# A change to a kernel

A Trainium2 kernel in raw Bass. Each change is traced through the code before it is run; then its result is given, and at the end why.

## The inputs

From the reference program:

~~~python
D_MODEL = 2048
BATCH = 1
SEQ = 256
DEPTH = 2
D_MIX = D_MODEL
EPS = 1e-6
SWA_HEAD_DIM = 64
SWA_HEADS = D_MIX // 2 // SWA_HEAD_DIM
SWA_KV_HEADS = 4
SWA_GROUP = SWA_HEADS // SWA_KV_HEADS
SWA_WIDTH = SWA_HEADS * SWA_HEAD_DIM
SWA_KV_WIDTH = SWA_KV_HEADS * SWA_HEAD_DIM
WINDOW = 128
ROT_DIM = SWA_HEAD_DIM // 4
ROPE_THETA = 500000.0
SG_WIDTH = D_MIX // 4
SG_GROUPS = 8
SG_GROUP_DIM = SG_WIDTH // SG_GROUPS
SG_CHUNK = 128
GLA_HEADS = 4
GLA_WIDTH = D_MIX // 4
GLA_DV = GLA_WIDTH // GLA_HEADS
GLA_DK = GLA_DV // 2
GLA_KEY_WIDTH = GLA_HEADS * GLA_DK
GLA_GATE_RANK = 16
GLA_GATE_TAU = 16.0
GLA_CHUNK = 64
IN_SIZES = (SWA_WIDTH, SWA_KV_WIDTH, SWA_KV_WIDTH,
            SG_WIDTH, SG_WIDTH,
            GLA_KEY_WIDTH, GLA_KEY_WIDTH, GLA_WIDTH,
            GLA_GATE_RANK,
            D_MIX)
IN_PROJ_WIDTH = SWA_WIDTH + 2 * SWA_KV_WIDTH + 2 * SG_WIDTH + 2 * GLA_KEY_WIDTH + GLA_WIDTH + GLA_GATE_RANK + D_MIX
CHUNK = 64
Q_BLOCK = 128
HA = 8
HB = 4
def setup_inputs(seed=0):
    out = dict(first_inputs(seed))
    for name, value in second_inputs(seed + 1).items():
        if name != "x":
            out[name + "_2"] = value
    return out
def setup_inputs(seed=0):
    import zlib
    import numpy as np
    out = dict(_drawn_inputs(seed))
    spreads = {}
    factors = {'swa_sinks': 7.861,
     'sg_ln_g': 6.328,
     'sg_ln_b': 8.0,
     'gla_b_gate': 3.141,
     'gla_norm_g': 2.973,
     'attn_norm_2': 3.655,
     'q_a_norm_2': 8.0,
     'kv_a_norm_2': 8.0,
     'lambda_q1_2': 7.929,
     'lambda_q2_2': 3.064,
     'lambda_k2_2': 3.648,
     'diff_subln_2': 5.616,
     'rel_bias_2': 7.268,
     'final_norm_2': 2.797}
    for name, (base, spread) in spreads.items():
        noise = np.random.default_rng([zlib.crc32(name.encode()), seed]).standard_normal(out[name].shape)
        drawn = base * np.exp(spread * noise) if base else spread * noise
        out[name] = __import__('jax').numpy.asarray(drawn.astype(out[name].dtype))
    for name, factor in factors.items():
        out[name] = (out[name] * factor).astype(out[name].dtype)
    return out
~~~

## The kernel

This version passes the check below. Parts that the changes do not touch are left out, as marked.

~~~python
from contextlib import ExitStack
import math
import numpy as np
import concourse.bass as bass
from concourse import mybir
F32 = mybir.dt.float32
F32R = mybir.dt.float32r
I32 = mybir.dt.int32
ACT = mybir.ActivationFunctionType
ALU = mybir.AluOpType
AX = mybir.AxisListType
P = 128
TOK = 2
D = 2048
KC = D // P
# ... lines 16 to 22 left out
GROUP = 1024
COLS = 512
# ... lines 25 to 31 left out
LEVELS = 7
# ... lines 33 to 36 left out
DFF = 4 * D
# ... lines 38 to 86 left out
class Tally:
# ... lines 88 to 92 left out
    def so_far(self, sem):
        return self.n.get(sem.name, 0)
QUARTERS = 4
QC = KC // QUARTERS
def weight_products():
    for q in range(QUARTERS):
        yield f"in{'abcd'[q]}0", "w_in", 0, q * QC, QC, 0, C_Z, C_Z // 8
    yield "z0", "w_in", 0, 0, KC, C_Z, D, COLS
    yield "out0", "w_out", 0, 0, KC, 0, D, COLS
# ... lines 102 to 104 left out
    yield "z1", "w_in", 1, 0, KC, C_Z, D, COLS
    yield "out1", "w_out", 1, 0, KC, 0, D, COLS
    tile = W2 // 8
    for l in range(DEPTH):
# ... lines 109 to 113 left out
        for name, k0, cnt in (("oa", 0, 8), ("ob", 8, 4), ("oc", 12, 4)):
            yield f"{name}{l}", "w_o_2", l, k0, cnt, 0, D, COLS
        for h in range(2):
            yield f"up{l}{h}", "w_up_2", l, 0, KC, h * UPC, UPC, COLS
            yield f"down{l}{h}", "w_down_2", l, h * UPC // P, UPC // P, 0, D, COLS
def per_group(width):
    return max(1, GROUP // width)
def group_major(w, k0, chunks, col0, ncols, width):
    per, tiles = per_group(width), ncols // width
    v = w[k0 * P:(k0 + chunks) * P, col0:col0 + ncols].reshape(chunks, P, tiles, width)
    return np.concatenate([v[k:k + per].transpose(2, 1, 0, 3).reshape(tiles, -1) for k in range(0, chunks, per)], axis=1)
class Job:
    def __init__(self, name, w, chunks, ncols, width, lhs, col0=0, lhs0=0, evac="act", swept=False,
                 pinned=False, tail=0):
        self.name, self.w, self.chunks, self.width, self.lhs = name, w, chunks, width, lhs
        self.kind = name.rstrip("01")
        self.layer = int(name[len(self.kind)])
        self.tiles = ncols // width
        self.col0, self.lhs0, self.evac, self.swept, self.pinned = col0, lhs0, evac, swept, pinned
        self.turns = self.tiles - pinned
        self.tail = tail
        per = per_group(width)
        self.groups = [(k, min(per, chunks - k)) for k in range(0, chunks, per)]
    def steps(self):
        tiles, groups = range(self.tiles), range(len(self.groups))
        return [(i, j) for j in groups for i in tiles] if self.swept else [(i, j) for i in tiles for j in groups]
    def in_tail(self, i, j):
        return i == self.tiles - 1 and j >= len(self.groups) - self.tail
def build(nc, io):
    ctx = ExitStack()
    with ctx:
# ... lines 145 to 179 left out
        x = sb("x", [P, TOK, D])
# ... lines 181 to 183 left out
        raw = sb("raw", [P, RAW_SLOTS, GROUP])
        w_lo = at("w_lo", [P, RAW_SLOTS, GROUP], F32R, cursor[0] - 4 * RAW_SLOTS * GROUP)
        def blocks(ring, slot, cnt, width):
            return ring[:, slot, 0:cnt * width].rearrange("p (c n) -> p c n", n=width)
        w_hi = sb("w_hi", [P, SPLIT_SLOTS, GROUP], F32R)
# ... lines 189 to 200 left out
        c_row = A1("c_row", [P, 2, GROUP])
# ... lines 202 to 224 left out
        xn = proj[:, :, C_Z:C_Z + D]
        gp = [proj[:, i // 2, D + i % 2 * COLS:D + (i % 2 + 1) * COLS] for i in range(4)]
# ... lines 227 to 262 left out
        frow = A3("frow", [P, D])
        fx = A3("fx", [P, TOK, D])
# ... lines 265 to 268 left out
        ps = ctx.enter_context(nc.psum_tensor("ps", [P, 8, COLS], F32))
# ... lines 270 to 272 left out
        class S:
# ... lines 274 to 283 left out
            group_multiplied = sem("group_multiplied")
            act_evacuated = sem("act_evacuated")
            dve_evacuated = sem("dve_evacuated")
# ... lines 287 to 295 left out
            squares_ready = sem("squares_ready")
            var_ready = sem("var_ready")
            rstd_ready = sem("rstd_ready")
# ... lines 299 to 309 left out
            first_token = sem("first_token")
            last_added = sem("last_added")
            y_ready = sem("y_ready")
            x_ready = sem("x_ready")
# ... lines 314 to 323 left out
            out_squared = sem("out_squared")
            out_scaled = sem("out_scaled")
# ... lines 326 to 334 left out
        jobs = {}
# ... lines 336 to 342 left out
        def mod_group(l, block, part):
            src = io["w_modT"][l, block * P:(block + 1) * P, part * GROUP:(part + 1) * GROUP]
            loads.append((src, GROUP))
# ... lines 346 to 349 left out
        def plan(*parts, mods=()):
            steps = []
            for job, times in parts:
                job.L, job.T = state["L"] + len(steps), state["T"]
                job.E = state[job.evac]
                n = job.tiles * len(job.groups)
# ... lines 356 to 358 left out
                jobs[job.name] = job
# ... lines 360 to 390 left out
        parts += [(product("z0", hT), [1, 1] + pace(13, 12) + pace(13, 17)),
                  (product("out0", hT, evac="dve", tail=1), pace(32, 30))]
        parts += [(product("in1", hT, swept=True), [0] + pace(22, 16)),
                  (product("rest1", hT), pace(16, 48)),
                  (product("z1", hT), pace(16, 32)),
                  (product("out1", hT, evac="dve", tail=TAIL), ())]
        cT = (cT_hi, cT_lo)
        for l in range(DEPTH):
            parts += [(job, ()) for job in (
# ... lines 400 to 402 left out
                *[job for h in range(2) for job in (
                    product(f"up{l}{h}", hT),
                    product(f"down{l}{h}", (uT_hi, uT_lo), evac="dve", tail=TAIL if l == DEPTH - 1 and h else 0))])]
# ... lines 406 to 412 left out
        def lead(name, *steps, first=0, at=lead_at):
            for b, L in enumerate(steps):
                at.setdefault(L, []).append((jobs[name], first + b))
        def after(name, *steps):
            return [jobs[name].L + k for k in steps]
# ... lines 418 to 449 left out
        class Walk:
# ... lines 451 to 457 left out
            def spread(self, first, last, mixer, slots):
                self.upto(first)
                for share in shares(slots):
                    self.upto(first + int((last - first) * share))
# ... lines 462 to 469 left out
        jobs_tailed = [job.name for job in order if job.tail]
        def tile_multiplied(job, i):
            return job.L + job.steps().index((i, len(job.groups) - 1)) + 1
# ... lines 473 to 515 left out
        def mla_scores(t, hs):
            n = slice(t * P, (t + 1) * P)
# ... lines 518 to 577 left out
        def mix1(l):
            return jobs["z0" if l == 0 else "rest1"].L + 2, jobs[f"z{l}"].L + 31, mix1_slots(l)
        def mix_mla(l):
            return jobs[f"rest2{l}"].L + 2, jobs[f"rest2{l}"].L + 28, [1] * (1 + mla.slots(l))
        def mix_dif(l):
            return jobs[f"rest2{l}"].L + 28, jobs[f"oa{l}"].L + 8, [1] * (dif.slots(l) + 2)
        def mix_chk(l):
            return jobs[f"oa{l}"].L + 8, jobs[f"ob{l}"].L + 5, [1] * (1 + chk.slots(l))
        def rstd_value(l, k):
            return 11 + 4 * l + k + 1
        def x_complete(eng, l, half):
            if half == 1:
                eng.wait_ge(S.dve_evacuated, jobs[f"oc{l}"].E + 4)
            elif l:
                eng.wait_ge(S.dve_evacuated, jobs[f"down{l - 1}1"].E + 4)
            else:
                eng.wait_ge(S.x_ready, 4 * DEPTH)
        @block.sync
        def _(sp):
# ... lines 597 to 600 left out
            for G, (src, size) in enumerate(loads):
                slot = G % RAW_SLOTS
                if G >= RAW_SLOTS:
                    before = G - RAW_SLOTS
                    if before in multiplied_of:
                        sp.wait_ge(S.group_multiplied, multiplied_of[before])
# ... lines 607 to 609 left out
            for t, c in ((0, slice(0, D)), (1, slice(FINAL, D))):
# ... lines 611 to 614 left out
        def _(pool):
            n = Tally()
            def rsqrt(cnt, at=0):
                pool.wait_ge(S.var_ready, n(S.var_ready))
                pool.tensor_tensor(stat[:, 8 + at:8 + at + cnt], stat[:, at:at + cnt], minus_half[:, 0:cnt], ALU.pow
                                   ).then_inc(S.rstd_ready, 1)
            pool.memset(minus_half[:], -0.5).then_inc(S.pool_step, 1)
            pool.wait_ge(S.pool_step, 1)
            pool.dma_start(stat[:, 32:34].bitcast(I32), io["positions"]).then_inc(S.positions_landed, 16)
            pool.memset(k1T[HD:P, :, 0], 0.0).then_inc(S.swa_padded, 1)
            pool.wait_ge(S.swa_padded, 1)
            pool.memset(k1T[0:HD, :, 1], 0.0).then_inc(S.swa_padded, 1)
            pool.wait_ge(S.swa_padded, 2)
            rsqrt(2)
            pool.wait_ge(S.group_multiplied, jobs["ind0"].L)
            for dst, src in ((cst[:, CONST_FIRST:], io["const"][:, CONST_FIRST:]), (cols2[:], io["cols2"]),
                             (sinks[:], io["swa_sinks"].partition_broadcast(P)),
                             (gnorm[:], io["gla_norm_g"].partition_broadcast(P)),
                             (gup[:], io["gla_w_gate_up"].rearrange("l r n -> r l n")),
                             (levels[:], io["levels"])):
                pool.dma_start(dst, src).then_inc(S.small_landed, 16)
            for l in range(DEPTH):
# ... lines 637 to 643 stand in the diff
                    pool.wait_ge(S.swa_padded, 2 * l + 2)
                pool.dma_start(sgln[:, 0], io["sg_ln_g"][l].partition_broadcast(P)).then_inc(S.norm_rows_landed, 16)
                pool.dma_start(sgln[:, 1], io["sg_ln_b"][l].partition_broadcast(P)).then_inc(S.norm_rows_landed, 16)
                if l == 0:
                    rsqrt(2)
                pool.wait_ge(S.neg_max_ready, len(swa.groups) * l + 1)
                pool.dma_start(sgwT[:], io["sg_wT"][l]).then_inc(S.rows_landed, 16)
                if l:
                    rsqrt(2)
# ... lines 653 to 660 stand in the diff
                pool.wait_ge(S.rope_padded, 2 * l + 1)
                pool.memset(krT[0:ROPE, 1], 0.0).then_inc(S.rope_padded, 1)
                pool.wait_ge(S.rope_padded, 2 * l + 2)
                pool.dma_start(lam4[:], io["lambdas"][l].partition_broadcast(P)).then_inc(S.rows_landed, 16)
                pool.dma_start(bias_d[:], io["diff_bias"].rearrange("p (h k) -> p h k", h=4)).then_inc(S.rows_landed, 16)
                rsqrt(2)
                rsqrt(4, 4)
                pool.wait_ge(S.mla_done, l + 1)
                pool.memset(kaT2[HD:P, :, 0], 0.0).then_inc(S.dif_padded, 1)
                pool.wait_ge(S.dif_padded, 2 * l + 1)
                pool.memset(kaT2[0:HD, :, 1], 0.0).then_inc(S.dif_padded, 1)
                pool.wait_ge(S.dif_padded, 2 * l + 2)
                pool.dma_start(bias_c[:], io["rel"][l]).then_inc(S.rows_landed, 16)
                pool.dma_start(subln[:], io["diff_subln_2"][l].partition_broadcast(P)).then_inc(S.rows_landed, 16)
                rsqrt(8)
                rsqrt(2)
            pool.wait_ge(S.group_multiplied, jobs["down11"].L)
            pool.dma_start(frow[:], io["final_norm_2"].partition_broadcast(P)).then_inc(S.rows_landed, 16)
            rsqrt(1, 0)
            rsqrt(1, 1)
        @block.scalar
        def _(act):
# ... lines 683 to 686 left out
            def hi(job, j, L):
                G = group_at[L]
                act.wait_ge(raw_landed[G % RAW_SLOTS], 16 * (G // RAW_SLOTS + 1))
                if L >= SPLIT_SLOTS:
                    act.wait_ge(S.group_multiplied, L - SPLIT_SLOTS + 1)
# ... lines 692 to 694 left out
            def evacuate(job, i):
                act.wait_ge(S.group_multiplied, tile_multiplied(job, i))
                kind, l = job.kind, job.layer
                if kind == "up":
                    h = int(job.name[-1])
                    if h == 0 and i == 0:
                        act.wait_ge(S.rstd_ready, rstd_value(l, 3))
                    done = 2 * job.tiles * (2 * l + h)
# ... lines 703 to 708 left out
                    act.wait_ge(S.act_evacuated, job.E + i + 1)
# ... lines 710 to 730 left out
                for t in range(TOK):
# ... lines 732 to 736 left out
                    elif kind == "uq":
                        if i == 0 and t == 0:
                            act.wait_ge(S.rstd_ready, rstd_value(l, 1))
                        dst, scale = qm[:, t, c:c + job.width], stat[:, 12 + t:13 + t]
                    elif kind == "ukv":
                        dst, scale = kv[:, t, c:c + job.width], stat[:, 14 + t:15 + t]
                    else:
                        if kind == "c2" and i == 0:
                            act.wait_ge(S.rstd_ready, rstd_value(l, 0))
# ... lines 746 to 749 left out
            def split_bank(dst, b, scale=None, bias=None, layer=None):
                act.wait_ge(S.act_bank_filled, n(S.act_bank_filled))
                if layer is not None:
                    act.wait_ge(S.hcol_ready, QUARTERS * layer + 2 * b // QC + 1)
# ... lines 754 to 756 left out
                src = ps[:, 6 + (n.so_far(S.act_bank_filled) - 1) % 2]
                if scale is None:
                    act.activation(hf[:, u % 2].rearrange("p c n -> p (c n)"), src, ACT.Copy).then_inc(S.act_bank_drained, 1)
                    act.wait_ge(S.act_bank_drained, n.so_far(S.act_bank_filled))
                else:
# ... lines 762 to 767 left out
                    act.wait_ge(S.act_step, n(S.act_step))
                    act.wait_ge(S.act_bank_drained, n.so_far(S.act_bank_filled))
                act.activation(dst[:, 2 * b:2 * b + 2].rearrange("p c n -> p (c n)"),
                               hf[:, u % 2].rearrange("p c n -> p (c n)"), ACT.Copy).then_inc(S.lhs_hi, 1)
            def square_sums(i, src, junk):
                for t in range(TOK):
                    square_sum(t, i, src, junk)
            def square_sum(t, i, src, junk):
                act.activation(junk, src[:, t, i * COLS:(i + 1) * COLS], ACT.Square,
                               accum_out=stat[:, 16 + 4 * t + i:17 + 4 * t + i]).then_inc(S.squares_ready, 1)
                act.wait_ge(S.squares_ready, n(S.squares_ready))
            def squares_of(job, i, junk):
                act.wait_ge(S.dve_evacuated, job.E + i + 1)
                square_sums(i, x, junk)
            def tail(job, t):
                if job.kind == "out":
# ... lines 784 to 796 stand in the diff
                    act.activation(q1T[:, 0:4].rearrange("p h n -> p (h n)"), x[:, t, half * GROUP:(half + 1) * GROUP],
                                   ACT.Square, accum_out=stat[:, 16 + 4 * t + half:17 + 4 * t + half]
                                   ).then_inc(S.squares_ready, 1)
                    act.wait_ge(S.squares_ready, n(S.squares_ready))
            def out_squares(job, i, tokens=range(TOK)):
                for t in tokens:
                    a = act.activation(probs[:, t, 0:COLS], ps[:, bank(job, i, t)], ACT.Square,
                                       accum_out=stat[:, 16 + 4 * t + i:17 + 4 * t + i])
                    a.then_inc(S.out_squared, 1)
                act.wait_ge(S.out_squared, n(S.out_squared, len(tokens)))
            def split(job, b):
                l = job.layer
                if job.kind in ("ina", "inb", "inc", "ind", "in"):
                    split_bank(hT_hi, b, hcol, mod[:, l], l)
                elif job.kind == "c2":
                    split_bank(hT_hi, b, cols2[:, l, 0:KC])
                elif job.kind == "uq":
                    split_bank(cT_hi, b, cols2[:, l, 32:36])
                elif job.kind == "up":
                    split_bank(hT_hi, b, cols2[:, l, KC:2 * KC])
                else:
                    split_bank(hT_hi, b)
            def wide():
                prev = None
# ... lines 821 to 827 stand in the diff
                    for group in splits[:1] if L else ():
                        hi(*group)
                    for turn in lead_at.get(L, ()):
# ... lines 831 to 836 stand in the diff
                        prev = None
                    if job.kind == "out" and i and j == 1:
                        act.wait_ge(S.group_multiplied, tile_multiplied(job, i - 1))
                        out_squares(job, i - 1)
                    if i and j == 3 and job.kind == "down" and job.name[-1] == "1":
                        squares_of(job, i - 1, junk_m[:])
                    if j == last:
                        prev = (job, i) if job.evac == "act" and not pinned(job, i) else None
                    yield
            def bank_copy(dst, width=COLS, scale=1.0):
                parts_copy([(0, dst.shape[0], dst)], width, scale)
            def parts_copy(parts, width=COLS, scale=1.0):
                act.wait_ge(S.act_bank_filled, n(S.act_bank_filled))
                b = 6 + (n.so_far(S.act_bank_filled) - 1) % 2
                for p0, p1, dst in parts:
                    src = ps[p0:p1, b, 0:width]
# ... lines 853 to 895 left out
            def mixers1(l):
                if l == 0:
                    d = jobs["ind0"]
                    act.wait_ge(S.group_multiplied, d.L + d.tiles * len(d.groups))
# ... lines 900 to 907 left out
                if l == 0:
                    act.wait_ge(S.dve_evacuated, d.E + 6)
# ... lines 910 to 928 left out
            act.wait_ge(S.const_landed, 48)
            act.activation(c_row[:], c_row[:], ACT.Silu).then_inc(S.c_ready, 1)
            act.wait_ge(S.tables, 1)
            act.activation(cs1[:].rearrange("p a t n -> p (a t n)"), cs1[:].rearrange("p a t n -> p (a t n)"), ACT.Sin
                           ).then_inc(S.ang_ready, 1)
            act.wait_ge(S.x_landed, 16)
            walk = Walk(wide())
            for l in range(DEPTH):
                walk.upto(jobs["in1"].L if l else 0)
                if l == 0:
                    for i in range(D // COLS):
                        square_sums(i, x, probs[:, 0, 0:COLS])
                    act.wait_ge(S.rstd_ready, 1)
                    for i in range(D // COLS):
                        for t in range(TOK):
# ... lines 944 to 951 stand in the diff
            act.wait_ge(S.small_landed, 16 * 6)
            for l in range(DEPTH):
                c2, oc_, up = (jobs[name] for name in (f"c2{l}", f"oc{l}", f"up{l}0"))
                walk.upto(c2.L + 2)
                if l == 0:
                    for i in range(D // COLS):
                        walk.upto(c2.L + 7 + i)
                        act.wait_ge(S.x_ready, 4 * (DEPTH - 1) + i + 1)
                        square_sums(i, x, probs2[:, 0])
                else:
                    squares_of(jobs[f"down{l - 1}1"], 3, probs2[:, 0])
                walk.upto(c2.L + 18)
                act.wait_ge(S.act_step, n.so_far(S.act_step))
                act.wait_ge(S.act_evacuated, c2.E + 2)
                for j, (t, c0, c1) in enumerate(((0, C_CQ2, C_CKV), (1, C_CQ2, C_CKV), (0, C_CKV, C_KR), (1, C_CKV, C_KR))):
                    act.activation(kv[:, 0, 0:c1 - c0], proj2[:, t, c0:c1], ACT.Square, accum_out=stat[:, 4 + j:5 + j]
                                   ).then_inc(S.squares_ready, 1)
                    act.wait_ge(S.squares_ready, n(S.squares_ready))
                first, last, slots = mix_mla(l)
                walk.spread(first, last, mla_steps(l), slots)
                first, last, slots = mix_dif(l)
                walk.spread(first, last, dif_steps(l), slots)
                first, last, slots = mix_chk(l)
                walk.spread(first, last, chk_steps(l), slots)
                for i in range(D // COLS):
# ... lines 977 to 980 left out
            act.wait_ge(S.rstd_ready, rstd_value(DEPTH, 1))
# ... lines 982 to 985 left out
        def _(dve):
# ... lines 987 to 996 left out
            def scaled_sum(job, i, t):
                return dve.tensor_tensor(out_sb[:, t, i * COLS:(i + 1) * COLS], ps[:, bank(job, i, t)], gp[i], ALU.mult)
            def update(t, k):
                return dve.scalar_tensor_tensor(out=x[:, t, k], in0=out_sb[:, t, k], scalar=stat[:, 8 + t:9 + t],
                                                in1=x[:, t, k], op0=ALU.mult, op1=ALU.add)
            def token_variance(t, parts=D // COLS):
                link(dve.tensor_reduce(stat[:, t:t + 1], stat[:, 16 + 4 * t:16 + 4 * t + parts], AX.X, ALU.add))
                variance([(t, t + 1, D)])
            def tail(job, t):
                i, l = job.tiles - 1, job.layer
                if t == 0:
                    dve.wait_ge(S.first_token, jobs_tailed.index(job.name) + 1)
                else:
                    dve.wait_ge(S.group_multiplied, job.L + job.tiles * len(job.groups))
                if job.kind == "out":
# ... lines 1012 to 1020 stand in the diff
                        scaled_sum(job, i, 1).then_inc(S.dve_evacuated, 1)
                        dve.wait_ge(S.dve_evacuated, job.E + i + 1)
                    else:
# ... lines 1024 to 1039 stand in the diff
                a = dve.tensor_tensor(x[:, t, k], x[:, t, k], ps[:, bank(job, i, t)], ALU.add)
                a.then_inc(S.last_added, 1)
                dve.wait_ge(S.last_added, t + 1)
                dve.wait_ge(S.rows_landed, 16 * (ROWS1 * DEPTH + ROWS2 * DEPTH + 1))
                dve.tensor_tensor(fx[:, t, k], x[:, t, k], frow[:, k], ALU.mult).then_inc(S.columns_ready, 1)
                dve.wait_ge(S.squares_ready, n(S.squares_ready, TOK * i + 1 if t == 0 else 1))
                token_variance(t)
                rstd()
# ... lines 1048 to 1053 stand in the diff
            def evacuate(job, i):
                dve.wait_ge(S.group_multiplied, tile_multiplied(job, i))
                if job.E + i:
                    dve.wait_ge(S.dve_evacuated, job.E + i)
                if job.kind == "out":
                    dve.wait_ge(S.out_squared, TOK * (job.layer * job.tiles + i + 1))
                    for t in range(TOK):
                        a = scaled_sum(job, i, t)
                    a.then_inc(S.dve_evacuated, 1)
                    return
                if job.kind in ("inb", "inc", "ind"):
                    if job.kind == "inb":
                        dve.wait_ge(S.act_evacuated, jobs["ina0"].E + i + 1)
                    v, b = proj[:, :, i * job.width:(i + 1) * job.width], bank(job, i, 0)
                    dve.tensor_tensor(v, v, ps[:, b:b + TOK, 0:job.width], ALU.add).then_inc(S.dve_evacuated, 1)
                    return
# ... lines 1070 to 1074 left out
                a.then_inc(S.dve_evacuated, 1)
# ... lines 1076 to 1099 left out
                    dve.wait_ge(S.group_read, G + 2)
                    quarter_columns(l, (block - KC) // QC)
            def quarter_columns(l, q):
                two = lambda v: v.rearrange("p (s k) -> p s k", s=2)[:, :, q * QC:(q + 1) * QC]
                m = two(mod[:, l, 0:2 * KC])
                a, b = (two(mod_part[:, l, 0:2 * KC, h]) for h in range(2))
                link(dve.tensor_tensor(m, a, b, ALU.add))
                link(dve.tensor_tensor(m, m, two(cols1[:, l, 16:16 + 2 * KC]), ALU.add))
                k = slice(q * QC, (q + 1) * QC)
                dve.scalar_tensor_tensor(out=hcol[:, k], in0=m[:, 1], scalar=1.0, in1=cols1[:, l, k],
                                         op0=ALU.add, op1=ALU.mult).then_inc(S.hcol_ready, 1)
            def y_part(l, k):
                at0, c, w = ((0, C_Q, 1024), (1024, C_SU, COLS), (1536, C_CV, COLS))[k]
                y = proj[:, :, C_Z + at0:C_Z + at0 + w]
                dve.wait_ge(S.act_evacuated, jobs[f"z{l}"].E + k + 2)
                dve.tensor_tensor(y, y, proj[:, :, c:c + w], ALU.mult).then_inc(S.y_ready, 1)
# ... lines 1116 to 1127 stand in the diff
                        lo(*group)
                    for turn in lead_at.get(L, ()):
                        split_bank(*turn)
                    for group in splits[1:]:
                        lo(*group)
                    if L in y_at:
                        y_part(*y_at[L])
                    last = len(job.groups) - 1
                    if prev and (j == min(2 if job.kind == "out" else 1, last) or job.swept):
                        evacuate(*prev)
                        prev = None
                    if job.kind == "up" and i and j == 7:
                        turned(i - 1)
                    if job.kind == "down" and i == 0 and j == 7:
                        turned(UPC // COLS - 1)
                    if j == last:
                        prev = (job, i) if job.evac == "dve" and not pinned(job, i) else None
                        if job.tail and i == job.tiles - 1:
# ... lines 1146 to 1149 left out
            def final_columns(i, t):
                dve.wait_ge(S.rows_landed, 16 * (ROWS1 * DEPTH + ROWS2 * DEPTH + 1))
                dve.wait_ge(S.dve_evacuated, jobs["down11"].E + i + 1)
                k = slice(i * COLS, (i + 1) * COLS)
                return dve.tensor_tensor(fx[:, t, k], x[:, t, k], frow[:, k], ALU.mult)
            def split_bank(job, b):
                dst_hi, dst_lo = job.lhs
                dve.wait_ge(S.lhs_hi, n(S.lhs_hi))
                u = n.so_far(S.lhs_hi) - 1
# ... lines 1159 to 1161 left out
            def turned(i):
                for half in range(2):
                    b = dve_bank()
                    k = slice(4 * i + 2 * half, 4 * i + 2 * half + 2)
# ... lines 1166 to 1169 left out
            def variance(parts):
# ... lines 1171 to 1174 left out
                v.then_inc(S.var_ready, 1)
                n(S.var_ready)
            def x_variance(parts=D // COLS):
                dve.wait_ge(S.squares_ready, n(S.squares_ready, TOK * parts))
                sum_tiles(parts)
            def sum_tiles(parts=D // COLS):
                link(dve.tensor_reduce(stat[:, 0:2], stat[:, 16:24].rearrange("p (t n) -> p t n", t=TOK)[:, :, 0:parts],
                                       AX.X, ALU.add))
                variance([(0, 2, D)])
            def rstd():
                dve.wait_ge(S.rstd_ready, n.so_far(S.var_ready))
            def rotate(heads_at, cos, sin, half, tmp, out_at=None):
                t1, t2 = heads_at(0, half), heads_at(half, 2 * half)
# ... lines 1188 to 1193 left out
                dve.tensor_tensor(out_at(0, half), a, b, ALU.subtract)
                return dve.tensor_tensor(out_at(half, 2 * half), c, d, ALU.add)
# ... lines 1196 to 1242 left out
            def rotation1(l):
                if l:
                    dve.wait_ge(S.act_evacuated, jobs[f"in{l}"].E + 3)
                else:
                    dve.wait_ge(S.dve_evacuated, jobs["ind0"].E + 3)
# ... lines 1248 to 1260 left out
            def spatial_norm(l):
                v = proj[:, :, C_SV:C_SV + COLS]
                if l:
                    dve.wait_ge(S.act_evacuated, jobs[f"rest{l}"].E + 3)
# ... lines 1265 to 1272 left out
                a.then_inc(S.var_ready, 1)
                n(S.var_ready)
                yield
                rstd()
# ... lines 1277 to 1287 left out
            def spatial(l):
# ... lines 1289 to 1299 left out
                for half in range(2):
                    b = dve_bank()
                    for j in range(4):
                        g = 4 * half + j
# ... lines 1304 to 1322 left out
            def scaled(lev):
                q, e, o = gq[:], glf[:, lev % 2], qlev[:, lev % 2]
                if lev <= LEVELS:
                    half = 2 ** lev // 2
                    q = q.rearrange("p v k (b n) -> p v (k b) n", n=2 * half)[:, :, :, half:]
                    o = o.rearrange("p v k (b n) -> p v (k b) n", n=half)
# ... lines 1329 to 1335 left out
            def consume(lev):
# ... lines 1337 to 1339 left out
                elif lev:
                    half = 2 ** lev // 2
                    b = dve_bank()
                    late = pairs[:, 0:2].rearrange("p t (h b n) -> p (t h) b n", h=GH, n=2 * half)[:, :, :, half:]
                    mask = levels[:, P + (lev - 1) * P // 2:P + lev * P // 2].rearrange("p (b n) -> p b n", n=half)
                    drained(dve.copy_predicated(late, mask.unsqueeze(1).broadcast_to([P, 2 * GH, P // 2 // half, half]),
                                                ps[:, b].rearrange("p (g b n) -> p g b n", g=2 * GH, n=half)))
# ... lines 1347 to 1352 left out
            def gla(l):
# ... lines 1354 to 1365 left out
                for kt in range(2):
                    for t in range(TOK):
                        s = slice(t * P, (t + 1) * P)
# ... lines 1369 to 1390 left out
                rstd()
# ... lines 1392 to 1407 left out
            def mla_steps(l):
# ... lines 1409 to 1411 left out
                dve.wait_ge(S.act_evacuated, jobs[f"ukv{l}"].E + 4)
# ... lines 1413 to 1427 left out
            def dif_steps(l, lam_init):
# ... lines 1429 to 1436 left out
                rstd()
# ... lines 1438 to 1450 left out
            link(dve.tensor_copy(stat[:, 34:36], stat[:, 32:34].bitcast(I32)))
            for t in range(TOK):
                link(dve.tensor_scalar(cs1[:, 1, t], K["inv_freq"], stat[:, 34 + t:35 + t], None, ALU.mult))
            ang, turn = cs1[:, 1].rearrange("p t n -> p (t n)"), turns[:]
            for part, quarter in ((0, 0.25), (1, 0.0)):
                r = cs1[:, part].rearrange("p t n -> p (t n)")
                link(dve.tensor_scalar(turn, ang, 1.0 / (2 * np.pi), quarter, ALU.mult, ALU.add))
                link(dve.tensor_scalar(turn, turn, ROUND, None, ALU.add))
                link(dve.tensor_scalar(turn, turn, ROUND, None, ALU.subtract))
                for j, c in enumerate(TWO_PI):
                    link(dve.scalar_tensor_tensor(out=r, in0=turn, scalar=-c, in1=ang if j == 0 else r,
                                                  op0=ALU.mult, op1=ALU.add))
                link(dve.tensor_scalar(r, r, float(np.pi / 2) if part == 0 else 0.0, None, ALU.add))
                a = dve.tensor_scalar(r, r, PI_BELOW, -PI_BELOW, ALU.min, ALU.max)
                if part == 0:
# ... lines 1466 to 1473 stand in the diff
                        a.then_inc(S.xn_ready, 1)
            dve.wait_ge(S.c_ready, 1)
            link(dve.memset(mod_part[:].rearrange("p l k h -> p (l k h)"), 0.0))
            for m in mods_first[0:4:2]:
                mod_pair(*m)
            x_variance()
            for m in mods_first[4::2]:
                mod_pair(*m)
# ... lines 1482 to 1493 stand in the diff
                    walk.upto(jobs["ind0"].L + 13)
                    finish(rotation)
                first, last, slots = mix1(l)
                walk.spread(first, last, mixers1(l), slots)
                walk.upto(o.L + 3)
                def diagonal(i):
                    for k in range(4):
                        a = dve.tensor_scalar(diag[i % 2][:, k * P:(k + 1) * P], ident, gcol[:, 4 * i + k:4 * i + k + 1],
                                              None, ALU.mult)
                    a.then_inc(S.diag_ready, 1)
                g = slice(2 * KC, 3 * KC)
                dve.wait_ge(S.group_read, mod_at[l, 3 * KC - 1, 1] + 1)
                link(dve.tensor_tensor(gcol[:], mod_part[:, l, g, 0], mod_part[:, l, g, 1], ALU.add))
                link(dve.tensor_tensor(gcol[:], gcol[:], cols1[:, l, 48:64], ALU.add))
                link(dve.tensor_tensor(gcol[:], gcol[:], cols1[:, l, 74:90], ALU.mult))
                diagonal(0)
                for i in range(D // COLS):
                    walk.upto(o.L + 4 + i)
                    if i + 1 < D // COLS:
# ... lines 1513 to 1516 left out
                if l:
                    walk.upto(jobs["c20"].L + 1)
                    update_tiles(l, (2, 3))
                dve.wait_ge(S.x_ready, 4 * (l + 1))
            for l in range(DEPTH):
                lam_init = 0.8 - 0.6 * math.exp(-0.3 * l)
                c2, up = jobs[f"c2{l}"], jobs[f"up{l}0"]
# ... lines 1524 to 1526 left out
                dve.wait_ge(S.squares_ready, n(S.squares_ready, 4))
                variance([(4, 6, C_CKV), (6, 8, C_KR - C_CKV)])
                first, last, slots = mix_mla(l)
                walk.spread(first, last, mla_steps(l), slots)
# ... lines 1531 to 1534 left out
                first, last, slots = mix_dif(l)
                walk.spread(first, last, dif_steps(l, lam_init), slots)
                first, last, slots = mix_chk(l)
                walk.spread(first, last, chk_steps(l), slots)
# ... lines 1539 to 1542 left out
        def _(pe):
# ... lines 1544 to 1554 left out
            def dve_done():
                pe.wait_ge(S.dve_bank_drained, n.so_far(S.dve_bank_filled))
# ... lines 1557 to 1561 left out
            def multiply(job, i, j, L, led_to):
# ... lines 1563 to 1565 left out
                elif j == 0 and T >= 2 and not pinned(job, i):
                    before = next(b for b in order if b.T <= T - 2 < b.T + b.turns)
                    if before.kind == "out":
                        pe.wait_ge(S.out_squared, TOK * (before.layer * before.tiles + T - 2 - before.T + 1))
                    pe.wait_ge(S.act_evacuated if before.evac == "act" else S.dve_evacuated,
                               before.E + T - 2 - before.T + 1)
                if not job.in_tail(i, j):
                    group_product(job, i, j, L, range(TOK), led_to).then_inc(S.group_multiplied, 1)
                    return
                mm = group_product(job, i, j, L, (0,), led_to)
                if j == len(job.groups) - 1:
                    mm.then_inc(S.first_token, 1)
                    for back in reversed(range(job.tail)):
                        group_product(job, i, j - back, L - back, (1,)).then_inc(S.group_multiplied, 1)
# ... lines 1580 to 1611 left out
            def lead_chunk(job, c, t):
                n_ = slice(c * P, (c + 1) * P)
# ... lines 1614 to 1626 left out
            def turn(job, b):
                kind, l = job.kind, job.layer
                if kind == "out":
                    pe.wait_ge(S.y_ready, 3 * l + (1, 1, 1, 1, 2, 2, 3, 3)[b])
                elif kind in ("ina", "in"):
                    pe.wait_ge(S.xn_ready, 4 * l + b // 2 + 1)
                elif kind == "c2" and l == 0:
                    pe.wait_ge(S.x_ready, 4 * (DEPTH - 1) + b // 2 + 1)
                elif kind in ("c2", "up"):
                    last = jobs[f"down{l - 1}1" if kind == "c2" else f"oc{l}"]
                    pe.wait_ge(S.dve_evacuated, last.E + b // 2 + 1)
                elif kind == "uq":
                    pe.wait_ge(S.act_evacuated, jobs[f"c2{l}"].E + 2)
                elif kind == "oa":
                    pe.wait_ge(S.mla_done, l + 1)
                elif kind == "ob":
                    pe.wait_ge(S.yd_ready, TOK * (l + 1))
                elif kind == "oc":
# ... lines 1645 to 1662 left out
            def spread(first, last, mixer, slots):
                walk.upto(first)
                for share in shares(slots):
                    more = first + int((last - first) * share) - walk.at
# ... lines 1667 to 1671 left out
            def attention(m, l):
                for i, (_, sources) in enumerate(m.prep):
# ... lines 1674 to 1676 left out
                    prepared = n.so_far(S.act_bank_filled)
                    if i % 2 or i == len(m.prep) - 1:
                        yield
                for s in range(len(m.groups) + m.lags[l]):
                    if s < len(m.groups):
# ... lines 1682 to 1689 left out
                        for j, w, q, k, first, last in m.scores(t, hs):
                            mm = pe.matmul(o[:, j:j + w], q, k, start=first, stop=last)
                        mm.then_inc(S.dve_bank_filled, 1)
                    copied = n.so_far(S.act_bank_filled)
# ... lines 1694 to 1710 left out
            def spatial(l):
# ... lines 1712 to 1716 left out
                for half in range(2):
                    b = dve_bank()
                    for j in range(4):
                        g = 4 * half + j
# ... lines 1721 to 1724 left out
            def gla(l):
                if l:
                    pe.wait_ge(S.act_evacuated, jobs[f"rest{l}"].E + 6)
                else:
                    pe.wait_ge(S.dve_evacuated, jobs["ind0"].E + 7)
                transposes([proj[:, t, C_CG:C_CG + RANK] for t in range(TOK)], RANK)
                transposes([proj[:, t, C_CQ + kt * P:C_CQ + (kt + 1) * P] for kt in range(2) for t in range(TOK)])
                prepared = n.so_far(S.act_bank_filled)
# ... lines 1733 to 1735 left out
                prepared = n.so_far(S.act_bank_filled)
# ... lines 1737 to 1742 left out
                def level(lev):
                    if lev == 0:
                        for t in range(TOK):
                            b = dve_bank()
                            n_ = slice(t * P, (t + 1) * P)
# ... lines 1748 to 1755 left out
                    tiles, width = (TOK, P // 2) if lev <= LEVELS else (1, P)
                    for t in range(tiles):
# ... lines 1758 to 1794 left out
            def mla_steps(l):
                yield
                pe.wait_ge(S.act_evacuated, jobs[f"ukv{l}"].E + 4)
                yield from attention(mla, l)
            def dif_steps(l):
                pe.wait_ge(S.act_evacuated, jobs[f"rest2{l}"].E + 2)
# ... lines 1801 to 1803 left out
            def chk_steps(l):
                pe.wait_ge(S.act_evacuated, jobs[f"rest2{l}"].E + 5)
# ... lines 1806 to 1808 left out
            for l in range(DEPTH):
                spread(*mix1(l)[:2], mixers1(l), mix1(l)[2])
                walk.upto(jobs[f"out{l}"].L + 3)
                for i in range(D // COLS):
# ... lines 1813 to 1826 left out
def kernel(**inputs):
# ... lines 1828 to 1850 left out
    io["out"] = nc.dram_tensor("out_0", (1, TOK * P, D), F32, kind="ExternalOutput").ap()
    build(nc, io)
    return run(nc, [sent], core_ids=[0]).results[0]["out_0"]
~~~

## The check

Each version is built for the chip and then run in the instruction-level simulator with its race detector on. The run must end, and the outputs must be finite and agree with the reference within bounds. A version can fail by a data race, a semaphore race, a deadlock, NaN or inf, wrong values, a read of memory that it has not written, or a refusal by the build. The simulator fills memory that was never written with NaN and refuses most reads of bytes that still belong to an earlier tile. The race detector takes semaphore waits and drains, with what follows from them, as order. Queue order serves between TensorE's matmuls and transposes, except in the row-tile case below; on another engine it does not order a compute instruction's write after an earlier compute instruction's read, whatever the distance. It also counts as data races, when nothing orders them, two engines on one PSUM bank and 32-partition quadrant, reads included; two matmuls from different row tiles of one tiling mode into one bank and quadrant; and two Pool instructions in which different Q7 cores both read or both write the same 16 partitions, the cores being counted from each operand's start partition. A wait on an engine's compute instruction covers its earlier compute instructions. Most reads of SBUF or PSUM bytes last written under another tensor's name are refused, padding included.

## Change 1, to the kernel above

~~~diff
--- before.py
+++ after.py
@@ -637,7 +637,7 @@
                 if l:
                     rsqrt(1, 1)
                     pool.wait_ge(S.rstd_ready, n.so_far(S.var_ready))
-                    pool.wait_ge(S.x_ready, 4 * l)
+                    pool.wait_ge(S.group_multiplied, jobs["in1"].L + 3)
                     pool.memset(k1T[HD:P, :, 0], 0.0).then_inc(S.swa_padded, 1)
                     pool.wait_ge(S.swa_padded, 2 * l + 1)
                     pool.memset(k1T[0:HD, :, 1], 0.0).then_inc(S.swa_padded, 1)
@@ -653,8 +653,10 @@
                 rsqrt(8)
                 rsqrt(1, 0)
                 if l == 0:
+                    rsqrt(1, 1)
                     rsqrt(1, 0)
-                rsqrt(1, 1)
+                else:
+                    rsqrt(1, 1)
             for l in range(DEPTH):
                 x_complete(pool, l, 0)
                 pool.memset(krT[ROPE:P, 0], 0.0).then_inc(S.rope_padded, 1)
@@ -784,13 +786,18 @@
                     if t == 0:
                         act.wait_ge(S.out_scaled, job.layer + 1)
                     else:
-                        if job.layer == 0:
-                            x_squares(0)
                         act.wait_ge(S.group_multiplied, job.L + job.tiles * len(job.groups))
                     out_squares(job, job.tiles - 1, (t,))
                 else:
                     act.wait_ge(S.last_added, t + 1)
                     square_sum(t, job.tiles - 1, x, junk_m[:])
+            def closing(job, i, j):
+                return job.name == "out0" and i == job.tiles - 1 and j == len(job.groups) - 1
+            def closing_squares(job):
+                act.wait_ge(S.first_token, jobs_tailed.index(job.name) + 1)
+                out_squares(job, job.tiles - 1, (0,))
+                act.wait_ge(S.group_multiplied, job.L + job.tiles * len(job.groups))
+                out_squares(job, job.tiles - 1, (1,))
             def x_squares(t):
                 for half in range(2):
                     act.wait_ge(S.x_ready, 2 * t + half + 1)
@@ -821,7 +828,9 @@
                 for job, i, j, L, splits in ahead(order):
                     if L == 0:
                         hi(*splits[0])
-                    if job.tail and i == job.tiles - 1 and j >= len(job.groups) - TOK:
+                    if closing(job, i, j):
+                        closing_squares(job)
+                    elif job.tail > 1 and i == job.tiles - 1 and j >= len(job.groups) - TOK:
                         tail(job, j - len(job.groups) + TOK)
                     for turn in lead_first.get(L, ()):
                         split(*turn)
@@ -831,6 +840,9 @@
                         split(*turn)
                     for group in splits[1:]:
                         hi(*group)
+                    if closing(job, i, j):
+                        for t in range(TOK):
+                            x_squares(t)
                     last = len(job.groups) - 1
                     if prev and (j == min(5 if job.kind == "c2" else 1, last) or job.swept):
                         evacuate(*prev)
@@ -944,8 +956,6 @@
                             k = slice(i * COLS, (i + 1) * COLS)
                             a = act.activation(xn[:, t, k], x[:, t, k], ACT.Copy, scale=stat[:, 8 + t:9 + t])
                         a.then_inc(S.xn_ready, 1)
-                else:
-                    x_squares(1)
                 first, last, slots = mix1(l)
                 walk.spread(first, last, mixers1(l), slots)
             walk.upto(jobs["c20"].L)
@@ -1012,9 +1022,6 @@
                     squared = TOK * (l * job.tiles + i) + t + 1
                     if t == 0:
                         scaled_sum(job, i, 0).then_inc(S.out_scaled, 1)
-                    if t and l == 0:
-                        dve.wait_ge(S.squares_ready, n(S.squares_ready, 2))
-                        token_variance(0, 2)
                     dve.wait_ge(S.out_squared, squared)
                     token_variance(t)
                     if t:
@@ -1024,16 +1031,11 @@
                         dve.wait_ge(S.dve_evacuated, job.E + i)
                         dve.wait_ge(S.out_scaled, l + 1)
                     rstd()
-                    if t and l:
+                    if t:
                         update_tiles(l, (0, 1))
                     else:
                         for half in range(2):
-                            a = update(t, slice(half * GROUP, (half + 1) * GROUP))
-                            if l == 0:
-                                a.then_inc(S.x_ready, 1)
-                    if t and l == 0:
-                        dve.wait_ge(S.x_ready, 4)
-                        normed(0)
+                            update(t, slice(half * GROUP, (half + 1) * GROUP))
                     return
                 k = slice(i * COLS, (i + 1) * COLS)
                 dve.wait_ge(S.dve_evacuated, job.E + i)
@@ -1048,6 +1050,32 @@
                 v = fx[:, t, t * FINAL:D]
                 dve.wait_ge(S.columns_ready, t + 1)
                 dve.tensor_scalar(v, v, stat[:, 8 + t:9 + t], None, ALU.mult).then_inc(S.final_ready, 1)
+            def closing(job):
+                i, last = job.tiles - 1, TOK * job.tiles
+                dve.wait_ge(S.first_token, jobs_tailed.index(job.name) + 1)
+                dve.wait_ge(S.out_squared, last - 1)
+                token_variance(0)
+                scaled_sum(job, i, 0).then_inc(S.out_scaled, 1)
+                dve.wait_ge(S.group_multiplied, job.L + job.tiles * len(job.groups))
+                dve.wait_ge(S.out_squared, last)
+                token_variance(1)
+                scaled_sum(job, i, 1).then_inc(S.dve_evacuated, 1)
+                dve.wait_ge(S.out_scaled, 1)
+                dve.wait_ge(S.dve_evacuated, job.E + i + 1)
+                for t in range(TOK):
+                    dve.wait_ge(S.rstd_ready, n.so_far(S.var_ready) - 1 + t)
+                    for half in range(2):
+                        update(t, slice(half * GROUP, (half + 1) * GROUP)).then_inc(S.x_ready, 1)
+                dve.wait_ge(S.squares_ready, n(S.squares_ready, 2))
+                token_variance(0, 2)
+                dve.wait_ge(S.x_ready, 4)
+                rstd()
+                normed(0, (0, 1))
+                dve.wait_ge(S.squares_ready, n(S.squares_ready, 2))
+                token_variance(1, 2)
+                normed(0, (2, 3))
+                rstd()
+                normed(1)
             def update_tiles(l, tiles):
                 for i in tiles:
                     update(1, slice(i * COLS, (i + 1) * COLS)).then_inc(S.x_ready, 1)
@@ -1116,12 +1144,14 @@
             def wide():
                 prev = None
                 for job, i, j, L, splits in ahead(order):
-                    if job.tail and i == job.tiles - 1 and j >= len(job.groups) - TOK:
+                    if job.tail > 1 and i == job.tiles - 1 and j >= len(job.groups) - TOK:
                         tail(job, j - len(job.groups) + TOK)
                     for m in mods_at.get(L, ()):
                         mod_product(*m)
                     if L == 0:
                         lo(*splits[0])
+                    if job.name == "out0" and i == job.tiles - 1 and j == len(job.groups) - 1:
+                        closing(job)
                     for turn in lead_first.get(L, ()):
                         split_bank(*turn)
                     for group in splits[:1] if L else ():
@@ -1466,8 +1496,8 @@
                     link(a)
             a.then_inc(S.tables, 1)
             dve.wait_ge(S.ang_ready, 1)
-            def normed(t):
-                for i in range(D // COLS):
+            def normed(t, tiles=range(D // COLS)):
+                for i in tiles:
                     k = slice(i * COLS, (i + 1) * COLS)
                     a = dve.tensor_scalar(xn[:, t, k], x[:, t, k], stat[:, 8 + t:9 + t], None, ALU.mult)
                     if t:
@@ -1482,12 +1512,7 @@
             walk = Walk(wide())
             for l in range(DEPTH):
                 o = jobs[f"out{l}"]
-                if l:
-                    dve.wait_ge(S.squares_ready, n(S.squares_ready, 2))
-                    token_variance(1, 2)
-                    rstd()
-                    normed(1)
-                else:
+                if l == 0:
                     walk.upto(jobs["ind0"].L + 11)
                     rotation = rotation1(l)
                     next(rotation)
~~~

### Trace

1. Hunks in order.
- Pool, layer 1: the wait before the `k1T` memsets moves from `x_ready` 4 to `group_multiplied` at `jobs["in1"].L + 3`.
- Pool rsqrt order at the end of layer 0 becomes columns 0, 1, 0, then 1 at the head of layer 1.
- ACT `tail`: `x_squares(0)` removed; new `closing` and `closing_squares` (`first_token`, `out_squared`, PSUM banks of out0's last tile, `probs`, `stat[:,16..]`).
- ACT `wide`: out0's last step calls `closing_squares`, then after its splits `x_squares(0)` and `x_squares(1)` (`q1T`, `squares_ready`).
- ACT layer loop: `x_squares(1)` removed.
- DVE `tail`: layer-0 branches removed; new `closing(job)` (`stat`, `out_sb`, `x`, `xn`, `x_ready`, `var_ready`).
- DVE `wide`: `closing` after `mods_at` at out0's last step; `tail` needs `job.tail > 1`.
- `normed` gains a tile list; the layer-1 variance and `normed(1)` leave the layer loop.

2. Geometry of out0. Width 512 gives `per_group` 2, so 16 chunks make 8 groups, with 4 tiles and 32 steps. With tail 1, only (i=3, j=7) is in the tail. PE does token 0 with `first_token`, then token 1 with the last `group_multiplied`. `first_token` index for out0 is 0, so both engines wait for 1. The count matches.

3. Does out1 still reach `tail`? Its `tail=TAIL`, and the value of TAIL is on a line left out. out0 is given an explicit 1 where out1 and the last down take the constant, so a value above 1 is indicated but not printed.

4. Can ACT and DVE block each other at the banks? ACT: `first_token` 1, `out_squares(..., (0,))` takes `out_squared` from 6 to 7 (tiles 0 to 2 gave 6; tile 2 was squared at i=3, j=1). It then waits for all 32 groups and takes 7 to 8. DVE waits for `last - 1` = 7, then for 8. ACT needs nothing from DVE here. DVE evacuated tile 2 at i=3, j=2. The chain runs one way.

5. PSUM collisions: a 512-column fp32 tile is a whole 2 KiB bank, and the Trainium skill's PSUM page makes two engines on one bank and quadrant an error, reads included. Token 0's bank: PE, then ACT after `first_token`, then DVE `scaled_sum(0)` after `out_squared` 7. Token 1's bank: PE, ACT after `group_multiplied`, DVE after 8. ACT's token-1 read may overlap DVE's token-0 read, in another bank. PE's reuse waits on `out_squared` and `dve_evacuated`; the latter's final increment sits on `scaled_sum(1)`, behind `scaled_sum(0)`. This closes.

6. Variance against Pool. Call the `var_ready` count after the first two variances V. DVE emits columns 0, 1, 0, 1. Pool does `rsqrt(1,0)`, `rsqrt(1,1)`, `rsqrt(1,0)`, then layer 1's `rsqrt(1,1)`. They match. In layer 1, the `else` keeps columns 0 then 1 for out1's tail. Four variances remain in total, so `rstd_value` stays right.

7. Stat hazards. The loop waits `rstd_ready` V-1 for token 0 and V for token 1, so `stat[:,8]` and `stat[:,9]` are written before the updates. `token_variance(0, 2)` overwrites `stat[:,0]`, which Pool finished reading at V-1; the second write of `stat[:,1]` follows V. Pool's third write of column 8 waits for a `var_ready` behind the updates that read it. The fourth writes column 9, while `normed(0, (2, 3))` reads column 8. No overlap.
ACT's `x_squares` writes stat 16, 17, 20, 21 after `x_ready`, whose updates follow both full `token_variance` reads. Closed.

8. `out_sb` and `x` on DVE. The Vector engine page warns that same-engine read-after-write needs a semaphore. Before the updates stand `S.out_scaled, 1` and `S.dve_evacuated, job.E + i + 1`, covering every earlier `scaled_sum`. Before `normed` stands `S.x_ready, 4`, covering all four updates. Then `rstd()` waits V+1; before `normed(1)`, `rstd()` waits V+2. Every producer has a wait.

9. Are the x counts right? Four updates raise `x_ready` to 1, 2, 3, 4. ACT waits for `2 * t + half + 1`: 1, 2 for token 0 and 3, 4 for token 1. Each token adds two to `squares_ready`, and DVE waits by two twice. Layer 1 adds 2 in its tail and 2 through `update_tiles(l, (2, 3))`, reaching 8. Its token-0 updates carry no increment, as in the old layer-1 path.

10. Overwriting `xn`: it is `proj[:, :, C_Z:C_Z + D]`, where the gated y stood. C_Z is 5648 - 2048 = 3600, while `gp` uses columns 2048 to 3071, so no gate is lost. PE transposed y before out0's last product; DVE has waited for out0's last `group_multiplied`, which covers them. `normed(1)` gives four `xn_ready`, taking 4 to 8, and each follows token 0's tiles. PE's `4 * l + b // 2 + 1` gets 5 to 8.

11. Does `x_squares` after the splits make a cycle? DVE inside `closing` waits for it before its own step-31 `lo` calls. ACT must first finish step-31 leads and `hi` calls. An in1 lead there would need `xn_ready` 5, hence `normed(1)`, hence these squares: a cycle. But the old `x_squares(1)` also came after `walk.upto(jobs["in1"].L)`, past all of step 31, and old `normed(1)` depended on it. A step-31 in1 lead would already have hung, so none is there.
The `hi` calls need raw loads and `group_multiplied`. Old ACT passed them before in1 could multiply, so they need at most out0's products. Slots held by any mods up to step 31 are freed before `closing`, since `mods_at` precedes it. Out0's last group was split before step 31, because both engines formerly waited for its product before that step's splits. No cycle remains.

12. `q1T` as junk for token 0: PE's layer-0 reads precede out0's products, and ACT gets that order through `x_ready`. Successive writes are separated by `squares_ready` waits. `probs` rows likewise have the `out_squared` wait between writes.

13. The Pool wait: in1 cannot multiply before `xn_ready` 5, which follows the four updates, so the new wait implies the old order for the earlier `k1T` reads. Could it deadlock? `normed(1)` needs the fourth rsqrt, which Pool does before this wait. in1's first three products use xn, hcol and weights, none awaiting a later Pool action in the printed lines. Mixers for layer 1 start at `rest1.L + 2`, after in1, so their `swa_padded` needs come later. The two memsets are still separated by `swa_padded`.

14. Names and legality: `closing` on DVE runs from the generator, built after `normed` is defined. `update` returns the instruction, so `.then_inc` works. Operands are the old ones with narrower tile lists; no new buffer appears.

15. Weighing. No printed access lacks an order and every count matches. The riskiest new access is DVE's `x` and `xn` work inside the walk, closed by `S.x_ready, 4`, the two `rstd()` waits and out0's full `group_multiplied`. The remaining doubt is in hidden lines: TAIL, the lead steps, and `variance`. The forecast is a pass.

Verdict before the run: it passes the check (chance of passing: 86 in 100).

### Result

The version passed the check. It also gave the right result on a Trainium2 chip.

## Why change 1 passed

A near version failed with a data race:

~~~text
PsumBankConflict: PSUM bank conflict (core 0): Activation READ(ps) and the earlier DVE READ(ps) both use PSUM bank 2, partitions 0-31, and nothing orders them: the earlier instruction is DVE instruction #526 and engine Activation is only synchronized with DVE instructions through #524.
Prior Instruction I-8340 : DVE TensorTensor wait:S[first_token]>=1 out=[dt.float32@proj_70_set+1536:[[11296, 128], [1, 512]]] in=[dt.float32@ps_set+1024:[[4096, 128], [1, 512]], dt.float32@proj_70_set+8208:[[11296, 128], [1, 512]]] op=AluOpType.mult  update:S[out_scaled]++1
[cut]
~~~

From that version to this one:

~~~diff
--- before.py
+++ after.py
@@ -1054,11 +1054,11 @@
                 i, last = job.tiles - 1, TOK * job.tiles
                 dve.wait_ge(S.first_token, jobs_tailed.index(job.name) + 1)
-                scaled_sum(job, i, 0).then_inc(S.out_scaled, 1)
                 dve.wait_ge(S.out_squared, last - 1)
                 token_variance(0)
+                scaled_sum(job, i, 0).then_inc(S.out_scaled, 1)
                 dve.wait_ge(S.group_multiplied, job.L + job.tiles * len(job.groups))
-                scaled_sum(job, i, 1).then_inc(S.dve_evacuated, 1)
                 dve.wait_ge(S.out_squared, last)
                 token_variance(1)
+                scaled_sum(job, i, 1).then_inc(S.dve_evacuated, 1)
                 dve.wait_ge(S.out_scaled, 1)
                 dve.wait_ge(S.dve_evacuated, job.E + i + 1)
~~~

The place that could most easily have broken is out0's last tile in PSUM, which ACT squares and DVE multiplies by the gate. In `closing`, DVE issues `scaled_sum(job, i, 0)` only after `dve.wait_ge(S.out_squared, last - 1)`, and `scaled_sum(job, i, 1)` only after `dve.wait_ge(S.out_squared, last)`. With four tiles and TOK 2 those are 7 and 8, the values that ACT's two `out_squares` calls reach, so each bank passes from PE to ACT to DVE.

The near version issued token 0's `scaled_sum` right after `first_token`, the very event that releases ACT's `out_squares(job, job.tiles - 1, (0,))`. Its message shows that DVE TensorTensor, waiting on `S[first_token]>=1` and updating `out_scaled`, against an Activation read, both on bank 2. Token 1 had the same gap: both engines waited only for the last `group_multiplied`. The message names token 0's pair only.

The rule is the PSUM page's: two engines on one bank and quadrant at once raise `PSUM_COLLISION`, reads against reads included. The message applies it as a missing order. No chip run of the near version is shown; this one gave the right result on a chip.

The trace in hindsight. Step 5 decided it: "DVE `scaled_sum(0)` after `out_squared` 7" is exactly the order that the near version lacks. 

Steps 3 and 11 rested on left-out lines: TAIL's value, the lead steps and the group placement. The pass, in the simulator and on the chip, settles that out1 is handled and that no cycle arises from ACT's squares standing after the splits. Step 15's riskiest access, the `x` and `xn` work, did hold; the near failure lay in the banks of step 5.

To carry over. When two engines read one PSUM bank and quadrant after the same producer signal, check that the second reader waits on the first reader's completion, not on the producer alone; reads against reads collide too.
